# A change to a kernel

A Trainium2 kernel in Tile. Each change is traced through the code before it is run; then its result is given, and at the end why.

## The inputs

From the reference program:

~~~python
D_MODEL = 1024
BATCH = 1
SEQ = 256
DEPTH = 4
CHUNK = 64
Q_BLOCK = 128
N_MIXERS = 3
RMS_EPS = 1e-6
DA_HEADS = D_MODEL // 128
DA_HEAD_DIM = 64
DA_V_DIM = 2 * DA_HEAD_DIM
ROPE_THETA = 500000.0
ROPE_DIM = DA_HEAD_DIM // 4
CONV_KERNEL = 31
GDN_K_HEADS = D_MODEL // 128
GDN_V_HEADS = 2 * GDN_K_HEADS
GDN_HEAD_DIM = 128
GDN_CONV = 4
GDN_KEY_DIM = GDN_K_HEADS * GDN_HEAD_DIM
GDN_VAL_DIM = GDN_V_HEADS * GDN_HEAD_DIM
GDN_IN_DIM = 2 * GDN_KEY_DIM + 2 * GDN_VAL_DIM + 2 * GDN_V_HEADS
D_FF = 256 * ((8 * D_MODEL // 3 + 255) // 256)
FFN_CONV = 3
N_ATTN = (DEPTH + 2) // 3
N_CONVM = (DEPTH + 1) // 3
N_GDN = DEPTH // 3
kernel_name = "hybrid_diffattn_conformer_gdn_trunk"
~~~

The reference program's inputs, by name, type and shape:

~~~text
x: float32 [1, 256, 1024]
positions: int32 [1, 256]
norm_mix: float32 [4, 1024]
norm_ffn: float32 [4, 1024]
norm_final: float32 [1024]
attn_w_qkv: float32 [2, 1024, 3072]
attn_lambda: float32 [2, 4, 64]
attn_subln: float32 [2, 128]
attn_w_o: float32 [2, 1024, 1024]
conv_w_in: float32 [1, 1024, 2048]
conv_b_in: float32 [1, 2048]
conv_dw: float32 [1, 31, 1024]
conv_dw_b: float32 [1, 1024]
conv_ln_g: float32 [1, 1024]
conv_ln_b: float32 [1, 1024]
conv_w_out: float32 [1, 1024, 1024]
conv_b_out: float32 [1, 1024]
gdn_w_in: float32 [1, 1024, 6176]
gdn_conv: float32 [1, 4, 4096]
gdn_a_log: float32 [1, 16]
gdn_dt_bias: float32 [1, 16]
gdn_norm: float32 [1, 128]
gdn_w_o: float32 [1, 2048, 1024]
ffn_w_in: float32 [4, 1024, 5632]
ffn_dw: float32 [4, 3, 5632]
ffn_dw_b: float32 [4, 5632]
ffn_w_out: float32 [4, 2816, 1024]
~~~

## The kernel

This version passes the check below. Parts that the changes do not touch are left out, as marked.

~~~python
import math
from contextlib import ExitStack
import concourse.bass as bass
import concourse.tile as tile
from concourse import mybir
from concourse._compat import with_exitstack
F32 = mybir.dt.float32
F32R = mybir.dt.float32r
I32 = mybir.dt.int32
AF = mybir.ActivationFunctionType
ALU = mybir.AluOpType
AX = mybir.AxisListType
D = 1024
S = 256
P = 128
KC = D // P
DFF = 2816
NP_ = DFF // P
HEADS = 8
VH = 16
RMS_EPS = 1e-6
LN_EPS = 1e-5
SUB_EPS = 1e-5
L2_EPS = 1e-6
ROPE_THETA = 500000.0
DEPTH = 4
RB = 5
N_RAW = 5
PE_TAPS = 11
PE_TAPS_LAST = 12
POOL_TAPS = 5
LAG = 2
TAIL = 4
WAIT = {"ba": 2, "ba1": 2, "ba2": 1, "ba3": 1, "k0": 2, "k": 1, "q0": 2, "q": 1, "v": 2,
        "x0": 31, "xn": 2, "x": 1, "x1": 1, "t": 1, "t1": 1, "m0": 1, "m1": 1, "m2": 1, "m3": 1,
        "s0": 1, "s1": 1, "s2": 1, "s3": 1, "s4": 2, "s5": 1}
def lambda_init_fn(layer):
    return 0.8 - 0.6 * math.exp(-0.3 * layer)
class Cols:
    def __init__(self):
        self.n = 0
        self.at = {}
    def add(self, name, n):
        self.at[name] = self.n
        self.n += n
    def __getitem__(self, name):
        return self.at[name]
COLS = Cols()
# ... lines 49 to 64 left out
C_ID, C_LE, C_GT, C_ONE, C_HALF = 0, P, 2 * P, 3 * P, 3 * P + P
N_CONST = C_HALF + 16
def gdn_order():
    order = [("k", i) for i in range(8)] + [("z", i) for i in range(16)]
    order += [("v", i) for i in range(16)]
    for g in range(4):
        order += [("q", 2 * g), ("q", 2 * g + 1)]
        if g > 1:
            order += [("o", 2 * g - 4), ("o", 2 * g - 3)]
    order += [("o", i) for i in range(4, VH - TAIL)]
    return order
@with_exitstack
def trunk(ctx: ExitStack, tc: tile.TileContext, xT, pos, wst, wba, params, consts, rows, lamp, out, layers=None, mark=None):
    nc = tc.nc
    ve, ac, gp, pe = nc.vector, nc.scalar, nc.gpsimd, nc.tensor
    layers = layers or [(i, j) for i in range(DEPTH) for j in (0, 1)]
    const = ctx.enter_context(tc.tile_pool(name="const", bufs=1))
    resid = ctx.enter_context(tc.tile_pool(name="resid", bufs=1))
    wpool = ctx.enter_context(tc.tile_pool(name="wpool", bufs=1))
    small = ctx.enter_context(tc.tile_pool(name="small", bufs=2))
    wk = ctx.enter_context(tc.tile_pool(name="wk", bufs=4, space=bass.MemoryType.PSUM))
    accp = ctx.enter_context(tc.tile_pool(name="accp", bufs=1, space=bass.MemoryType.PSUM))
    def bank(name="ps"):
        return wk.tile([P, 512], F32, name=name, tag="wk")
    h = resid.tile([P, KC, S], F32, name="h")
    hsrc = xT.rearrange("(k p) t -> p k t", p=P)
    prm = const.tile([P, COLS.n], F32, name="prm")
    nsplit = COLS["conv_b_in"]
    nc.sync.dma_start(out=prm[:, :nsplit], in_=params[:, :nsplit])
    cst = const.tile([P, N_CONST], F32, name="cst")
    rw = const.tile([P, 32], F32, name="rw")
    class Stream:
        def __init__(self):
            self.done = 0
            self.raw = None
            self.units = {}
            self.total = wst.shape[0]
        def upto(self, k, parts=1):
            n = 1024 // parts
            while self.done <= min(k, self.total - 1):
                u = self.done
                src = wpool.tile([P, 1024], F32, name="wraw", tag="wraw", bufs=N_RAW)
                hi = wpool.tile([P, 1024], F32R, name="whi", tag="whi", bufs=RB)
                lo = wpool.tile([P, 1024], F32R, name="wlo", tag="wlo", bufs=RB)
                for q in range(parts):
                    nc.sync.dma_start(out=src[:, q * n:(q + 1) * n], in_=wst[u, :, q * n:(q + 1) * n])
                for q in range(parts):
                    qs = slice(q * n, (q + 1) * n)
                    ac.copy(hi[:, qs], src[:, qs])
                    ve.tensor_tensor(lo[:, qs], src[:, qs], hi[:, qs].bitcast(F32), ALU.subtract)
                self.units[u] = (hi, lo)
                self.done += 1
        def take(self, first, n=1):
            self.upto(first + RB - 1)
            got = [self.units[first + i] for i in range(n)]
            return got
    st = Stream()
    pos_unit = [0]
    def nxt(n=1):
        got = st.take(pos_unit[0], n)
        pos_unit[0] += n
        return got
    ident = cst[:, C_ID:C_ID + P]
    tri_le = cst[:, C_LE:C_LE + P]
    tri_gt = cst[:, C_GT:C_GT + P]
# ... lines 130 to 132 left out
    def col(name, i):
        c = COLS[name] + i
        return prm[:, c:c + 1]
    def bc(ap, n):
        return ap.unsqueeze(1).to_broadcast([ap.shape[0], n, ap.shape[1]])
    def bcl(ap, n):
        return ap.unsqueeze(2).to_broadcast([ap.shape[0], ap.shape[1], n])
    xh = resid.tile([P, KC, S], F32R, name="xh")
    xl = resid.tile([P, KC, S], F32R, name="xl")
    rs_bc = resid.tile([P, S], F32, name="rs_bc")
    rs_tok = resid.tile([P, 2], F32, name="rs_tok")
    state = {}
    def norm_bank(b, gname, goff):
        norm_split(b, gname, goff)
        norm_sq(b)
    def norm_split(b, gname, goff):
        for f in (2 * b, 2 * b + 1):
            g = col(gname, goff + f)
            ac.activation(xh[:, f], h[:, f], AF.Identity, scale=g)
            ve.scalar_tensor_tensor(xl[:, f], h[:, f], g, xh[:, f].bitcast(F32), ALU.mult, ALU.subtract)
    def norm_sq(b):
        hb = h[:, 2 * b:2 * b + 2]
        if b == 0:
            state["sq"] = small.tile([P, 2, S], F32, name="sqacc", tag="sqacc", bufs=1)
            state["sqs"] = [state["sq"]]
            ac.activation(state["sq"], hb, AF.Square)
        else:
            sq = small.tile([P, 2, S], F32, name="sq", tag="sq", bufs=1)
            ac.activation(sq, hb, AF.Square)
            if b == 3:
                state["sqs"].append(sq)
            else:
                ve.tensor_tensor(state["sq"], state["sq"], sq, ALU.add)
    def token_rstd(ps, eps, dst):
        t = small.tile([P, 2], F32, name="ms", tag="ms")
        ve.tensor_scalar(t, ps, eps, None, ALU.add)
        gp.tensor_tensor(dst, t, neg_half[:, 0:2], ALU.pow)
    def row_bc(src, dst=None):
        ps = bank("psr")
        for tb in range(2):
            pe.matmul(ps[:, tb * P:(tb + 1) * P], src[:, tb:tb + 1].to_broadcast([P, P]), ident, start=True, stop=True)
        if dst is None:
            return ps[:, 0:S]
        ac.copy(dst, ps[:, 0:S])
    def norm_stat():
        ps = bank("psn")
        for n, sq in enumerate(state["sqs"]):
            for tb in range(2):
                for f in range(2):
                    pe.matmul(ps[:, tb:tb + 1], sq[:, f, tb * P:(tb + 1) * P], ones_n[:, 0:1], start=(n == 0 and tb == 0 and f == 0), stop=(n == 1 and tb == 1 and f == 1))
        token_rstd(ps[:, 0:2], RMS_EPS, rs_tok)
    def split_act(pool, a, name, bufs):
        hi = pool.tile(list(a.shape), F32R, name=name + "h", tag=name + "h", bufs=bufs)
        lo = pool.tile(list(a.shape), F32R, name=name + "l", tag=name + "l", bufs=bufs)
        ac.copy(hi, a)
        ve.tensor_tensor(lo, a, hi.bitcast(F32), ALU.subtract)
        return hi, lo
    def mm3(o, w, x, start, stop):
        pe.matmul(o, w[0], x[0], start=start, stop=False)
        pe.matmul(o, w[0], x[1], start=False, stop=False)
        pe.matmul(o, w[1], x[0], start=False, stop=stop)
    def feat_proj(o, unit):
        wh, wl = (u.rearrange("p (k f) -> p k f", k=KC) for u in unit)
        for k in range(KC):
            mm3(o, (wh[:, k], wl[:, k]), (xh[:, k], xl[:, k]), k == 0, k == KC - 1)
    def pair_proj(ps, units):
        ws = [[u.rearrange("p (k f) -> p k f", k=KC) for u in unit] for unit in units]
        for k in range(KC):
            for n, (wh, wl) in enumerate(ws):
                o = ps[:, n * S:(n + 1) * S]
                pe.matmul(o, wh[:, k], xh[:, k], start=(k == 0 and n == 0), stop=False)
                pe.matmul(o, wh[:, k], xl[:, k], start=False, stop=False)
                pe.matmul(o, wl[:, k], xh[:, k], start=False, stop=(k == KC - 1 and n == 1))
    class Out:
        def __init__(self, n, bias=None):
            self.acc = [accp.tile([P, 2, S], F32, name=f"acc{b}", tag=f"acc{b}") for b in range(4)]
            self.n = n
            self.done = [0] * 4
            self.bias = bias
        def add(self, b, unit, a):
            wh, wl = (u.rearrange("p (b f) -> p b f", b=KC) for u in unit)
            i = self.done[b]
            for f in range(2):
                fb = 2 * b + f
                mm3(self.acc[b][:, f], (wh[:, fb], wl[:, fb]), a, i == 0 and f == 0, False)
            self.done[b] += 1
        def drain(self, b):
            hb = h[:, 2 * b:2 * b + 2]
            if self.bias is None:
                ve.tensor_tensor(hb, self.acc[b], hb, ALU.add)
            else:
                for f in range(2):
                    ve.scalar_tensor_tensor(h[:, 2 * b + f], self.acc[b][:, f], col(self.bias, 2 * b + f), h[:, 2 * b + f], ALU.add, ALU.add)
        def finish(self, acts, after):
            for b in range(4):
                wh, wl = (u.rearrange("p (q f) -> p q f", q=TAIL) for u in nxt()[0])
                for q, a in enumerate(acts):
                    for f in range(2):
                        fs = slice(f * P, (f + 1) * P)
                        mm3(self.acc[b][:, f], (wh[:, q, fs], wl[:, q, fs]), a, False, q == TAIL - 1 and f == 1)
                self.drain(b)
                after(b)
    def drive(main, sides, flags):
        while main:
            if all(n in flags for n in main[0][0]):
                main.pop(0)[1]()
            for sd in list(sides):
                sd[0] -= 1
                if sd[0] <= 0:
                    try:
                        sd[0] = next(sd[1])
                    except StopIteration:
                        sides.remove(sd)
    def ffn(i, after):
        with ExitStack() as es:
            pool = es.enter_context(tc.tile_pool(name=f"ffn{i}", bufs=3))
# ... lines 249 to 251 left out
            def up_proj(p):
                ps = bank("psu")
                if p == 0:
                    pair_proj(ps, nxt(2))
                    norm_stat()
                    return ps
                for gv in range(2):
                    feat_proj(ps[:, gv * S:(gv + 1) * S], nxt()[0])
                    if p == 1 and gv == 0:
                        row_bc(rs_tok, rs_bc)
                return ps
            def up_act(p, ps):
                s = pool.tile([P, 2, S], F32, name="fs")
                ve.tensor_tensor(s, ps.rearrange("p (g t) -> p g t", g=2), bc(rs_bc, 2), ALU.mult)
                y = pool.tile([P, 2, S], F32, name="fy")
                for gv in range(2):
                    c = (i * NP_ + p) * 6 + gv * 3
                    ac.activation(y[:, gv], s[:, gv], AF.Identity, scale=col("ffn_dw", c + 2), bias=col("ffn_dw_b", (i * NP_ + p) * 2 + gv))
                for j in (1, 2):
                    for gv in range(2):
                        c = (i * NP_ + p) * 6 + gv * 3
                        ve.scalar_tensor_tensor(y[:, gv, j:], s[:, gv, :S - j], col("ffn_dw", c + 2 - j), y[:, gv, j:], ALU.mult, ALU.add)
                sg = pool.tile([P, S], F32, name="fsg")
                ac.activation(sg, y[:, 0], AF.Silu)
                a = pool.tile([P, S], F32, name="fa")
                ve.tensor_tensor(a, sg, y[:, 1], ALU.mult)
                acts[p] = split_act(pool, a, "fact", 8)
            def down(p):
                u = nxt()[0]
                for b in range(4):
                    o.add(b, u, acts[p])
            for step in ffn_order():
                if step[0] == "up":
                    pss[step[1]] = up_proj(step[1])
                    if step[1] == 0:
                        continue
                    for p in ((0, 1) if step[1] == 1 else (step[1],)):
                        up_act(p, pss.pop(p))
                elif step[0] == "down":
                    down(step[1])
                else:
                    o.finish([acts[p] for p in range(step[1], NP_)], after)
    def rope_tables(rp, rope_c, rope_s):
        pos_i = rp.tile([P, S], I32, name="pos_i")
        nc.sync.dma_start(out=pos_i, in_=pos.to_broadcast([P, S]))
        ang = rp.tile([P, S], F32, name="ang")
        ve.tensor_copy(ang, pos_i)
        ve.tensor_scalar(ang, ang, col("inv", 0), None, ALU.mult)
        kk = rp.tile([P, S], F32, name="kk")
        magic = 12582912.0
        for big in (4096.0, 1.0):
# ... lines 303 to 309 left out
            ve.tensor_scalar(kk, ang, 1.0 / (2.0 * math.pi * big), magic, ALU.mult, ALU.add)
            ve.tensor_scalar(kk, kk, magic, None, ALU.subtract)
            for c in parts:
                ve.scalar_tensor_tensor(ang, kk, -c * big, ang, ALU.mult, ALU.add)
        pi = 3.1415925
        ve.tensor_scalar(ang, ang, pi, -pi, ALU.min, ALU.max)
        ve.scalar_tensor_tensor(kk, ang, -1.0, ang, ALU.mult, ALU.min)
        ve.tensor_scalar(kk, kk, math.pi / 2.0, None, ALU.add)
        ac.activation(rope_c, kk, AF.Sin)
        ac.activation(rope_s, ang, AF.Sin)
        ve.tensor_scalar(rope_s, rope_s, col("sgn", 0), None, ALU.mult)
    def attn(i, j, after):
        li = lambda_init_fn(i)
        with ExitStack() as es:
            pool = es.enter_context(tc.tile_pool(name=f"attn{i}", bufs=2))
            one = es.enter_context(tc.tile_pool(name=f"attn1{i}", bufs=1))
            cosr = one.tile([P, S], F32, name="cosr")
            sinr = one.tile([P, S], F32, name="sinr")
            rope_tables(one, cosr, sinr)
            v = one.tile([P, 2, D], F32, name="v")
            subl = one.tile([P, 1], F32, name="subl")
            ve.tensor_scalar(subl, col("subln", j), 1.0 - li, None, ALU.mult)
            lp = one.tile([P, 4, 64], F32, name="lp")
            nc.sync.dma_start(out=lp.rearrange("p a b -> p (a b)"), in_=lamp[j:j + 1].to_broadcast([P, 256]))
            lpp = one.tile([P, 2, 64], F32, name="lpp")
            lpv = lp.rearrange("p (a b) d -> p a b d", b=2)
            ve.tensor_tensor(lpp, lpv[:, :, 0], lpv[:, :, 1], ALU.mult)
            lsum = one.tile([P, 2], F32, name="lsum")
            ve.tensor_reduce(lsum, lpp, AX.X, ALU.add)
            lexp = one.tile([P, 2], F32, name="lexp")
            ac.activation(lexp, lsum, AF.Exp)
            nlam = one.tile([P, 1], F32, name="nlam")
# ... lines 342 to 346 left out
            def vproj(half, q):
                def main():
# ... lines 349 to 351 left out
                    wh, wl = (u.rearrange("p (k f) -> p k f", k=2) for u in nxt()[0])
                    for tb in range(2):
                        ts = slice(tb * P, (tb + 1) * P)
                        for k2 in range(2):
                            k = 2 * q + k2
                            mm3(pv[tb], (xh[:, k, ts], xl[:, k, ts]), (wh[:, k2], wl[:, k2]), k == 0, k == KC - 1)
                    if half == 0 and q == 2:
                        norm_stat()
                    if q == 3:
                        if half == 0:
                            row_bc(rs_tok, rs_bc)
                            ve.tensor_tensor(cosr, cosr, rs_bc, ALU.mult)
                            ve.tensor_tensor(sinr, sinr, rs_bc, ALU.mult)
                        for tb in range(2):
                            ac.activation(v[:, tb, half * 512:(half + 1) * 512], pv[tb], AF.Copy, scale=rs_tok[:, tb:tb + 1])
                        flags.add(("v", half))
                return main
            def qk(hd, z):
                def main():
# ... lines 371 to 376 left out
                    raw = pool.tile([P, 2, S], F32, name="qkraw")
                    ac.copy(raw.rearrange("p a t -> p (a t)"), ps)
                    sh = pool.tile([P, 2, S], F32, name="qksh")
                    ve.stream_shuffle(sh.rearrange("p a t -> p (a t)"), raw.rearrange("p a t -> p (a t)"), list(range(8, 16)) + list(range(8)) + list(range(16, 32)))
                    ve.tensor_tensor(sh, sh, bc(sinr, 2), ALU.mult)
                    rot = pool.tile([P, 2, S], F32, name="qkrot", bufs=3)
                    ve.tensor_tensor(rot, raw, bc(cosr, 2), ALU.mult)
                    ve.tensor_tensor(rot, rot, sh, ALU.add)
                    sides.append([3, core(hd, rot)])
                return main
            def core(hd, rot):
                def cbank(name, n):
                    if hd < HEADS // 2:
                        return accp.tile([P, 512], F32, name=name, tag=f"acc{n}")
                    return bank(name)
                def tiny(name, *shape):
                    return pool.tile([P, *shape], F32, name=name, bufs=6)
                pss = [accp.tile([P, 512], F32, name="psc", tag=f"acc{m}") for m in range(2)]
# ... lines 395 to 402 left out
                pr = pool.tile([P, 2, 2, S], F32, name="pr", bufs=5)
                for m in range(2):
                    ve.memset(pss[m][0:64].rearrange("p (a b) -> p a b", b=S)[:, :, 64:128], -1e30)
                    for qb in range(2):
                        ve.tensor_reduce(mx[:, qb, m:m + 1], pss[m][:, qb * P:(2 * qb + 1) * P], AX.X, ALU.max)
                ve.tensor_scalar(nmx, mx, -0.125, None, ALU.mult)
                for m in range(2):
                    for qb in range(2):
                        nk = (qb + 1) * P
                        ac.activation(pr[:, qb, m, 0:nk], pss[m][:, qb * P:qb * P + nk], AF.Exp, bias=nmx[:, qb, m:m + 1], scale=0.125, accum_out=sums[:, qb, m:m + 1])
                rs = tiny("rsum", 2, 2)
                ve.reciprocal(rs, sums)
                cc = tiny("cc", 2)
                ve.scalar_tensor_tensor(cc, sums[:, :, 0], nlam, rs[:, :, 1], ALU.mult, ALU.mult)
                for qb in range(2):
                    nk = (qb + 1) * P
# ... lines 419 to 423 left out
                for qb in range(2):
                    for kb in range(qb + 1):
                        n = (qb + kb) * P
                        pe.transpose(out=pt[:, n:n + P], in_=pr[:, qb, 0, kb * P:(kb + 1) * P], identity=ident)
                at = pool.tile([P, 3, P], F32, name="at")
                ac.copy(at.rearrange("p a q -> p (a q)"), pt[:, 0:384])
# ... lines 430 to 435 left out
                os = pool.tile([P, 2, P], F32, name="os")
                for qb in range(2):
                    ac.activation(os[:, qb], po[:, qb * P:(qb + 1) * P], AF.Square, scale=rs[:, qb, 0:1], accum_out=ss[:, qb:qb + 1])
                t = tiny("st", 2)
                ve.tensor_scalar(t, ss, 1.0 / P, SUB_EPS, ALU.mult, ALU.add)
                gp.tensor_tensor(t, t, neg_half[:, 0:2], ALU.pow)
                sc = tiny("sc", 2)
                ve.tensor_tensor(sc, t, rs[:, :, 0], ALU.mult)
                for qb in range(2):
                    ac.activation(os[:, qb], po[:, qb * P:(qb + 1) * P], AF.Copy, scale=sc[:, qb:qb + 1])
                yield 1
                pT = cbank("poT", 2)
                for qb in range(2):
                    pe.transpose(out=pT[:, qb * P:(qb + 1) * P], in_=os[:, qb], identity=ident)
                oh = pool.tile([P, S], F32R, name="oh", bufs=HEADS)
                ol = pool.tile([P, S], F32R, name="ol", bufs=HEADS)
                ac.activation(oh, pT[:, 0:S], AF.Identity, scale=subl)
                ve.scalar_tensor_tensor(ol, pT[:, 0:S], subl, oh.bitcast(F32), ALU.mult, ALU.subtract)
                acts[hd] = (oh, ol)
                flags.add(("o", hd))
            def down(hd):
                def main():
                    if hd == 0:
                        store["out"] = Out(HEADS)
                    u = nxt()[0]
                    for b in range(4):
                        store["out"].add(b, u, acts[hd])
                return main
            def fin():
                store["out"].finish([acts[hd] for hd in range(HEADS - TAIL, HEADS)], after)
            main = [((), vproj(0, q)) for q in range(4)]
            main += [((), qk(hd, z)) for hd in range(HEADS) for z in range(2)]
            main += [((), vproj(1, q)) for q in range(4)]
            main += [((("o", hd),), down(hd)) for hd in range(HEADS - TAIL)]
            main.append((tuple(("o", hd) for hd in range(HEADS)), fin))
            drive(main, sides, flags)
    def conformer(after):
        with ExitStack() as es:
            pool = es.enter_context(tc.tile_pool(name="cf", bufs=2))
            one = es.enter_context(tc.tile_pool(name="cf1", bufs=1))
            c = one.tile([P, KC, S], F32, name="cc")
            psum = accp.tile([P, 512], F32, name="psum", tag="acc0")
            ptok = accp.tile([P, 512], F32, name="ptok", tag="acc1")
            m0 = one.tile([P, S], F32, name="m0")
            us = {}
            sqs = {}
            def glu(b):
                ps = bank("pcu")
                if b == 0:
                    pair_proj(ps, nxt(2))
                    norm_stat()
                    us[0] = ps
                    return
                for gv in range(2):
                    feat_proj(ps[:, gv * S:(gv + 1) * S], nxt()[0])
                    if b == 1 and gv == 0:
                        row_bc(rs_tok, rs_bc)
                if b == 1:
                    glu_act(0, us.pop(0))
                glu_act(b, ps)
            def glu_act(b, ps):
                s = pool.tile([P, 2, S], F32, name="cs")
                ve.tensor_tensor(s, ps.rearrange("p (g t) -> p g t", g=2), bc(rs_bc, 2), ALU.mult)
                sg = pool.tile([P, S], F32, name="csg")
                ac.activation(sg, s[:, 1], AF.Sigmoid, bias=col("conv_b_in", KC + b))
                u = pool.tile([P, 30 + S], F32, name="cu", bufs=3)
                gp.memset(u[:, 0:30], 0.0)
                ve.scalar_tensor_tensor(u[:, 30:], s[:, 0], col("conv_b_in", b), sg, ALU.add, ALU.mult)
                us[b] = u
            def conv(b):
# ... lines 506 to 508 left out
                for n, j in enumerate(range(npe)):
                    dg = pool.tile([P, P], F32, name="dg", bufs=6)
# ... lines 511 to 517 left out
                ya, yc = (pool.tile([P, S], F32, name=f"cy{n}") for n in range(2))
                acc = accp.tile([P, 2, S], F32, name="cyp", tag=f"acc{2 + b % 2}")
                def tap(j, out, y, op=ALU.add):
                    ve.scalar_tensor_tensor(out, u[:, j:j + S], col("conv_dw", b * 31 + j), y, ALU.mult, op)
                ac.activation(ya, u[:, 30:], AF.Identity, scale=col("conv_dw", b * 31 + 30), bias=col("conv_dw_b", b))
                ac.activation(yc, u[:, 29:29 + S], AF.Copy, scale=col("conv_dw", b * 31 + 29))
                for j in range(npe, npo):
                    t = pool.tile([P, S], F32, name="ct", bufs=3)
# ... lines 526 to 540 left out
            def shift():
                pm = bank("pm0")
                pe.matmul(pm[:, 0:S], ones_n, c[:, 0], start=True, stop=True)
                ac.activation(m0, pm[:, 0:S], AF.Copy, scale=float(KC))
            def square(b):
                if b < 2:
                    ve.tensor_tensor(c[:, b], c[:, b], m0, ALU.subtract)
                sqs[b] = pool.tile([P, S], F32, name="csq", bufs=3)
                ac.activation(sqs[b], c[:, b], AF.Square)
            def stat(b):
# ... lines 551 to 557 left out
                if b == KC - 2:
                    row = one.tile([1, 512], F32, name="crow")
# ... lines 560 to 574 left out
            st4 = one.tile([P, 4], F32, name="cst4")
            mm = one.tile([P, 2], F32, name="cmm")
            tk = one.tile([P, 2], F32, name="ctk")
# ... lines 578 to 588 left out
            for b in range(KC):
                nrm = pool.tile([P, S], F32, name="cnrm")
                ve.tensor_tensor(nrm, c[:, b], pr[:, 0:S], ALU.mult)
                ve.tensor_tensor(nrm, nrm, pr[:, S:2 * S], ALU.subtract)
                a = pool.tile([P, S], F32, name="ca")
# ... lines 594 to 600 left out
    def gdn(after):
        NS = 32
        with ExitStack() as es:
            one = es.enter_context(tc.tile_pool(name="gd1", bufs=1))
            pool = es.enter_context(tc.tile_pool(name="gdw", bufs=2))
            LU = one.tile([P, NS, P], F32, name="LU")
            D0 = one.tile([P, NS, P], F32, name="D0")
            kT = one.tile([P, HEADS, S], F32, name="kT")
            v = one.tile([P, 2, VH, P], F32, name="gv")
            zs = one.tile([P, 2, VH, P], F32, name="zs")
# ... lines 611 to 614 left out
            def w2k(tag, *shape, dt=F32, src=None, bufs=2):
                n = 1
                for d in shape:
                    n *= d
                t = (src or pool).tile([P, 512], dt, name=tag, tag=tag, bufs=bufs)[:, 0:n]
                if len(shape) == 2:
                    t = t.rearrange("p (a b) -> p a b", b=shape[1])
                return t
            def tiny(name, *shape):
                return one.tile([P, *shape], F32, name=name)
            def two(x):
                return x.unsqueeze(3).to_broadcast([P, 2, x.shape[2], 2])
            def q4(ps):
                return ps.rearrange("p (a b) -> p a b", a=4)
            def flat(x):
                return x.rearrange("p a b -> p (a b)")
# ... lines 631 to 636 left out
            def ba_main():
                wb = one.tile([P, KC * 32], F32, name="wb")
# ... lines 639 to 649 left out
            def ba_chain():
# ... lines 651 to 678 left out
                for half in range(2):
                    for q in (2 * half, 2 * half + 1):
                        for c in range(2):
# ... lines 682 to 684 left out
                            ps = accp.tile([P, 512], F32, name="pE", tag=f"acc{t}")
# ... lines 686 to 689 left out
                    yield WAIT["ba3"]
            def conv(src, base, dst, act=True):
                s = w2k("wA", 2, S)
                ve.tensor_tensor(s, src, bc(rs_bc, 2), ALU.mult)
                y = w2k("wB", 2, S) if dst is None else dst
                for n in range(2):
                    ac.activation(y[:, n], s[:, n], AF.Identity, scale=col("gdn_conv", (base + n) * 4 + 3))
                for j in (1, 2, 3):
                    for n in range(2):
                        ve.scalar_tensor_tensor(y[:, n, j:], s[:, n, :S - j], col("gdn_conv", (base + n) * 4 + 3 - j), y[:, n, j:], ALU.mult, ALU.add)
                if act:
                    ac.activation(y, y, AF.Silu)
                return y
            def proj(kind, n):
                def main():
# ... lines 705 to 717 left out
                    if kind == "k":
                        dst = kT[:, n - 1:n + 1]
                        conv(ps.rearrange("p (g t) -> p g t", g=2), 8 + n - 1, dst, False)
                        sides.append([WAIT["k0"], k_post(n - 1)])
                    elif kind == "v":
                        for r in range(2):
                            ac.copy(flat(v[:, r, n - 1:n + 1]), ps[:, r * S:(r + 1) * S])
                        flags.add(("raw", n // 2))
                    else:
                        qT = store["gsc"].tile([P, 2, S], F32, name="qT", bufs=3)
# ... lines 728 to 731 left out
            def square(x):
                sq = w2k("wC", 2, S)
                ac.activation(sq, x, AF.Square)
                return sq
            def sumsq(sq, ps):
                for n in range(2):
                    for tb in range(2):
                        pe.matmul(ps[:, 2 * tb + n:2 * tb + n + 1], sq[:, n, tb * P:(tb + 1) * P], one_col, start=True, stop=True)
            def k_post(kh):
                hs = slice(kh, kh + 2)
# ... lines 742 to 749 left out
                ssk = tiny(f"ssk{kh}", 2, 2)
                ve.tensor_scalar(flat(ssk), ps, L2_EPS, None, ALU.add)
                rk = tiny(f"rk{kh}", 2, 2)
                gp.tensor_tensor(flat(rk), flat(ssk), neg_half[:, 0:4], ALU.pow)
# ... lines 754 to 762 left out
                gm = w2k("wD", 4, P)
                ve.tensor_tensor(gm, q4(ps), bc(tri_le, 4), ALU.mult)
                for n in range(2):
                    for c in range(2):
# ... lines 767 to 771 left out
            def v_chain():
                while "X0" not in flags:
                    yield 1
                pend = None
                for m in range(HEADS + 1):
                    while m < HEADS and ("raw", m) not in flags:
                        yield 1
                    if m < HEADS:
                        vT = conv(v[:, :, 2 * m:2 * m + 2].rearrange("p a b c -> p a (b c)"), 16 + 2 * m, None)
                    if pend is not None:
                        n, x = pend
                        pt = bank("pvt")
                        for tb in range(2):
                            for r in range(2):
                                pe.transpose(out=pt[:, (2 * tb + r) * P:(2 * tb + r + 1) * P], in_=x[:, r, tb * P:(tb + 1) * P], identity=ident)
                        for tb in range(2):
                            ac.activation(flat(v[:, tb, n:n + 2]), pt[:, tb * S:(tb + 1) * S], AF.Copy, scale=rinv[:, tb, n // 2:n // 2 + 1])
                        flags.add(("v", n // 4, n % 4 // 2))
                    pend = (2 * m, vT)
                    yield WAIT["v"]
            def zproj(n):
                def main():
                    gq, q = n // 4, n % 4
                    if q == 0:
                        store["z"] = [accp.tile([P, 512], F32, name="pz", tag=f"acc{2 + tb}") for tb in range(2)]
                    psz = store["z"]
                    wh, wl = (u.rearrange("p (k f) -> p k f", k=2) for u in nxt()[0])
                    for tb in range(2):
                        ts = slice(tb * P, (tb + 1) * P)
                        for k2 in range(2):
                            k = 2 * q + k2
                            mm3(psz[tb], (xh[:, k, ts], xl[:, k, ts]), (wh[:, k2], wl[:, k2]), k == 0, k == KC - 1)
                    if q == 3:
                        for tb in range(2):
                            ac.activation(flat(zs[:, tb, 4 * gq:4 * gq + 4]), psz[tb], AF.Silu, scale=rs_tok[:, tb:tb + 1])
                        flags.add(("z", gq))
                return main
            def tri_chain():
# ... lines 810 to 812 left out
                tri = es2.enter_context(tc.tile_pool(name="gtri", bufs=1))
                Ls = tri.tile([P, 32, 32], F32, name="Ls")
                X = tri.tile([P, 32, 32], F32, name="X")
                T2 = tri.tile([P, NS, 64], F32, name="T2")
# ... lines 817 to 823 left out
                for j in range(31):
                    n, m = 31 - j, j + 1
                    tmp = tri.tile([P, 512], F32, name="ltmp", tag="l2k", bufs=2)
# ... lines 827 to 842 left out
                def l1a(g16):
                    py = bank("py")
                    for s in range(2):
                        r0, r1 = 64 * s, 64 * s + 32
                        for n in range(16):
                            sy = g16 * 16 + n
                            pe.matmul(py[r1:r1 + 32, 32 * n:32 * n + 32], LU[r0:r0 + 32, sy, r1:r1 + 32], T2[r0:r0 + 32, sy, 0:32], start=True, stop=True)
                    ysb = tri.tile([P, 512], F32, name="ysb", tag="l2k", bufs=2).rearrange("p (a b) -> p a b", b=32)
                    for s in range(2):
                        r1 = 64 * s + 32
                        ac.activation(flat(ysb[r1:r1 + 32]), py[r1:r1 + 32], AF.Copy, scale=-1.0)
                    return ysb
                def l1b(g16, ysb):
# ... lines 856 to 869 left out
                def l2a(g8):
                    py = bank("py2")
                    for n in range(8):
                        sy = g8 * 8 + n
                        pe.matmul(py[64:128, 64 * n:64 * n + 64], LU[0:64, sy, 64:128], T2[0:64, sy], start=True, stop=True)
                    ysb = tri.tile([P, 512], F32, name="ysb2", tag="l2k", bufs=2).rearrange("p (a b) -> p a b", b=64)
                    ac.activation(flat(ysb[64:128]), py[64:128], AF.Copy, scale=-1.0)
                    return ysb
                def l2b(g8, ysb):
                    pu = bank("pu2")
                    for n in range(8):
                        sy = g8 * 8 + n
                        pe.matmul(pu[0:64, 64 * n:64 * n + 64], ysb[64:128, n], LU[64:128, sy, 64:128], start=True, stop=True)
                    ac.copy(LU[0:64, g8 * 8:g8 * 8 + 8, 64:128], pu[0:64].rearrange("p (a b) -> p a b", b=64))
# ... lines 884 to 900 left out
                store["gsc"] = es.enter_context(tc.tile_pool(name="gsc", bufs=2))
                flags.add("T")
            def q_post(n, qT):
# ... lines 904 to 907 left out
                ssq = tiny(f"ssq{n}", 2, 2)
                ve.tensor_scalar(flat(ssq), pss[:, 0:4], L2_EPS, None, ALU.add)
                gp.tensor_tensor(flat(ssq), flat(ssq), neg_half[:, 0:4], ALU.pow)
                rqs = tiny(f"rqs{n}", 2, 4)
                ve.tensor_scalar(rqs.rearrange(v4, r=2), two(ssq), P ** -0.5, None, ALU.mult)
                rq2 = tiny(f"rq2{n}", 2, 4)
                ve.scalar_tensor_tensor(rq2, rqs, 1.0 / P, rqs, ALU.mult, ALU.mult)
# ... lines 915 to 920 left out
                am = w2k("wD", 4, P)
                ve.tensor_tensor(am, q4(ps), bc(tri_le, 4), ALU.mult)
                for m in range(2):
                    for c in range(2):
                        s0 = c * VH + 2 * (n + m)
                        ve.tensor_tensor(D0[:, s0:s0 + 2], bc(am[:, 2 * m + c], 2), D0[:, s0:s0 + 2], ALU.mult)
                yield 1
                pkt = bank("pkt")
                for m in range(2):
                    pe.transpose(out=pkt[:, m * P:(m + 1) * P], in_=kT[:, n + m, 0:P], identity=ident)
                ac.copy(kT[:, n:n + 2, 0:P], pkt[:, 0:S].rearrange("p (a b) -> p a b", a=2))
                flags.add(("q", n // 2))
            acts = {}
            def gate(c, hg, src):
                rqs, rq2 = store["rq", hg // 4]
                ss = small.tile([P, 4], F32, name="gss", tag="gss")
                junk = w2k("wC", 4, P)
                for n in range(4):
                    ac.activation(junk[:, n], src[:, n], AF.Square, accum_out=ss[:, n:n + 1])
                t = small.tile([P, 4], F32, name="gtt", tag="gtt")
                ve.tensor_tensor(t, ss, rq2[:, c], ALU.mult)
                ve.tensor_scalar(t, t, RMS_EPS, None, ALU.add)
                gp.tensor_tensor(t, t, neg_half[:, 0:4], ALU.pow)
                sc2 = small.tile([P, 4], F32, name="gs2", tag="gs2")
                ve.tensor_tensor(sc2, t, rqs[:, c], ALU.mult)
                for n in range(4):
                    ve.scalar_tensor_tensor(zs[:, c, hg + n], src[:, n], sc2[:, n:n + 1], zs[:, c, hg + n], ALU.mult, ALU.mult)
            def scan(i):
                hg = 4 * i
# ... lines 950 to 955 left out
                for n in range(4):
                    pe.matmul(pv[:, n * P:(n + 1) * P], LU[:, hg + n], v[:, 0, hg + n], start=True, stop=True)
                vn = w2k("wE", 4, P, src=sc_, bufs=3)
                ve.tensor_tensor(vn, q4(pv), bcl(sj[:, 0, hs], P), ALU.mult)
                vne = w2k("wC", 4, P)
                for n in range(4):
                    ac.activation(vne[:, n], vn[:, n], AF.Copy, scale=eg[:, 1, 0, hg + n:hg + n + 1])
                yield WAIT["s0"]
                pS = bank("pS")
# ... lines 965 to 979 left out
                for m in range(2):
                    pe.matmul(pq[:, m * S:(m + 1) * S], qT[:, m, P:S], flat(St[:, 2 * m:2 * m + 2]), start=True, stop=True)
                qS = w2k("wE", 4, P, src=sc_, bufs=3)
                for n in range(4):
                    ac.activation(qS[:, n], pq[:, n * P:(n + 1) * P], AF.Copy, scale=eg[:, 0, 1, hg + n:hg + n + 1])
                yield WAIT["s2"]
                flags.add(("s", i))
                pv = bank("pv1")
                for n in range(4):
                    pe.matmul(pv[:, n * P:(n + 1) * P], LU[:, VH + hg + n], v[:, 1, hg + n], start=True, stop=True)
                vn = w2k("wE", 4, P, src=sc_, bufs=3)
                ve.tensor_tensor(vn, q4(pv), bcl(sj[:, 1, hs], P), ALU.mult)
                yield WAIT["s3"]
# ... lines 993 to 998 left out
                for m in range(2):
# ... lines 1000 to 1002 left out
                    for r in range(2):
                        for tb in range(2):
                            pe.transpose(out=pt[:, (2 * r + tb) * P:(2 * r + tb + 1) * P], in_=zs[:, tb, hg + 2 * m + r], identity=ident)
                    oh = sc_.tile([P, 2, S], F32R, name="goh", bufs=2)
                    ol = sc_.tile([P, 2, S], F32R, name="gol", bufs=2)
                    pt3 = pt.rearrange("p (a b) -> p a b", a=2)
                    gcol = col("gdn_norm", 0)
                    ac.activation(oh, pt3, AF.Identity, scale=gcol)
                    ve.scalar_tensor_tensor(ol, pt3, gcol, oh.bitcast(F32), ALU.mult, ALU.subtract)
                    for r in range(2):
                        acts[hg + 2 * m + r] = (oh[:, r], ol[:, r])
                    flags.add(("o", i, m))
                    yield WAIT["s5"]
            def down(n):
                def main():
                    if "out" not in store:
                        store["out"] = Out(VH)
                    u = nxt()[0]
                    for b in range(4):
                        store["out"].add(b, u, acts[n])
                    flags.add(("d", n))
                return main
            def fin():
                store["out"].finish([acts[n] for n in range(VH - TAIL, VH)], after)
            main = []
            steps = {"k": proj, "v": proj, "q": proj, "z": zproj, "o": down}
            needs = {"q": lambda n: ("T",), "o": lambda n: (("o", n // 4, n % 4 // 2),)}
            for kind, n in gdn_order():
                step = steps[kind](kind, n) if steps[kind] is proj else steps[kind](n)
                main.append((needs[kind](n) if kind in needs else (), step))
            main.append(((("o", 3, 1),), fin))
            sides += [[1, tri_chain()], [1, v_chain()]] + [[1, scan(i)] for i in range(4)]
            drive(main, sides, flags)
    def names(k):
        if k >= len(layers):
            return "norm_final", 0
        i, s = layers[k]
        return ("norm_ffn" if s else "norm_mix"), i * KC
    def after_of(k):
        nm, off = names(k + 1)
        def last(b):
            norm_sq(b)
            for f in (2 * b, 2 * b + 1):
                ac.activation(h[:, f], h[:, f], AF.Identity, scale=col(nm, f))
        return last if k + 1 == len(layers) else lambda b: norm_bank(b, nm, off)
    warm = small.tile([P, P], F32, name="warm", tag="warm", bufs=1)
    ve.memset(warm, 0.0)
    ac.copy(small.tile([P, 1], F32, name="warm1", tag="warm1", bufs=1), warm[:, 0:1])
    ps = bank("psw")
    for n in range(3):
        pe.matmul(ps.rearrange("p (a b) -> p a b", a=4), warm, bc(warm, 4), start=True, stop=True)
    nm, off = names(0)
    for b in range(4):
        nc.sync.dma_start(out=h[:, 2 * b:2 * b + 2], in_=hsrc[:, 2 * b:2 * b + 2])
        norm_split(b, nm, off)
        st.upto(b, 2 if b == 0 else 1)
        norm_sq(b)
    nc.sync.dma_start(out=cst, in_=consts)
    st.upto(4)
    nc.sync.dma_start(out=rw, in_=rows.to_broadcast([P, 32]))
    nc.sync.dma_start(out=prm[:, nsplit:], in_=params[:, nsplit:])
    for k, (i, s) in enumerate(layers):
        if mark:
            mark(nc, (i, s))
        if s:
            ffn(i, after_of(k))
        elif i % 3 == 0:
            attn(i, i // 3, after_of(k))
        elif i % 3 == 1:
            conformer(after_of(k))
        else:
            gdn(after_of(k))
    norm_stat()
    rs = row_bc(rs_tok)
    od = out.rearrange("(k p) t -> p k t", p=P)
    for b in range(4):
        hb = h[:, 2 * b:2 * b + 2]
        ve.tensor_tensor(hb, hb, bc(rs, 2), ALU.mult)
        nc.sync.dma_start(out=od[:, 2 * b:2 * b + 2], in_=hb)
def ffn_order():
    order = []
    last = NP_ - TAIL
    for p in range(NP_):
        order.append(("up", p))
        c = (p - 1 - LAG) // 2
        if p % 2 == 1 and c >= 0 and p < NP_ - 3:
            order += [("down", 2 * c), ("down", 2 * c + 1)]
    done = sum(1 for o in order if o[0] == "down")
    order += [("down", p) for p in range(done, last)]
    order.append(("finish", last))
    return order
def pack(inp, layers=None):
    import numpy as np
    layers = layers or [(i, j) for i in range(DEPTH) for j in (0, 1)]
    a = {k: np.asarray(v) for k, v in inp.items()}
    units = []
    def feat(w):
        return w.reshape(KC, P, P).transpose(1, 0, 2).reshape(P, 1024)
    def tok(w):
        return w.reshape(2, P, 512).transpose(1, 0, 2).reshape(P, 1024)
    def outs(w):
        n = w.shape[0] // P
        tail = w[(n - TAIL) * P:].reshape(TAIL, P, 4, 256).transpose(2, 1, 0, 3).reshape(4, P, 1024)
        return [w[b * P:(b + 1) * P] for b in range(n - TAIL)] + list(tail)
    for i, s in layers:
        if s:
            wi, wo = a["ffn_w_in"][i], outs(a["ffn_w_out"][i])
            for step in ffn_order():
                if step[0] == "up":
                    p = step[1]
                    for gv in range(2):
                        c = gv * DFF + p * P
                        units.append(feat(wi[:, c:c + P]))
                elif step[0] == "down":
                    units.append(wo[step[1]])
                else:
                    units += wo[step[1]:]
        elif i % 3 == 0:
            w, wo = a["attn_w_qkv"][i // 3], a["attn_w_o"][i // 3]
            def vhalf(half):
                return [tok(w[q * 256:(q + 1) * 256, 2048 + half * 512:2048 + (half + 1) * 512]) for q in range(4)]
# ... lines 1124 to 1130 left out
        elif i % 3 == 1:
# ... lines 1132 to 1136 left out
            units += outs(wo)
        else:
            w, wo = a["gdn_w_in"][i // 3], a["gdn_w_o"][i // 3]
            wo = outs(wo)
            for kind, n in gdn_order():
                if kind == "o":
                    units.append(wo[n])
                elif kind == "z":
                    c = 4096 + (n // 4) * 512
                    q = n % 4
                    units.append(tok(w[q * 256:(q + 1) * 256, c:c + 512]))
                else:
                    c = {"q": 0, "k": 1024, "v": 2048}[kind] + n * P
                    units.append(feat(w[:, c:c + P]))
            units += wo[VH - TAIL:]
    wst = np.stack(units)
    wba = a["gdn_w_in"][0][:, 6144:6176].reshape(KC, P, 32).transpose(1, 0, 2).reshape(P, KC * 32)
    prm = np.zeros((P, COLS.n), np.float32)
    def put(name, x):
        x = x.reshape(-1, P)
        prm[:, COLS[name]:COLS[name] + x.shape[0]] = x.T
    put("norm_mix", a["norm_mix"])
# ... lines 1159 to 1162 left out
    put("conv_b_in", a["conv_b_in"][0])
    put("conv_dw", a["conv_dw"][0].reshape(31, KC, P).transpose(1, 0, 2))
    put("conv_dw_b", a["conv_dw_b"][0])
    put("conv_ln_g", a["conv_ln_g"][0])
    put("conv_ln_b", a["conv_ln_b"][0])
    put("conv_b_out", a["conv_b_out"][0])
    put("gdn_conv", a["gdn_conv"][0].reshape(4, 32, P).transpose(1, 0, 2))
    put("ffn_dw", a["ffn_dw"].reshape(DEPTH, 3, 2, NP_, P).transpose(0, 3, 2, 1, 4))
    put("ffn_dw_b", a["ffn_dw_b"].reshape(DEPTH, 2, NP_, P).transpose(0, 2, 1, 3))
    half = 8
    inv = np.power(np.float32(ROPE_THETA), -np.arange(half, dtype=np.float32) * np.float32(2.0) / np.float32(16))
    d = np.arange(P) % 64
    prm[:, COLS["inv"]] = np.where(d < 16, inv[d % 8], 0.0)
    prm[:, COLS["sgn"]] = np.where(d < 8, -1.0, 1.0)
    cst = np.zeros((P, N_CONST), np.float32)
    r = np.arange(P)
    cst[:, C_ID:C_ID + P] = np.eye(P)
    cst[:, C_LE:C_LE + P] = r[:, None] <= r[None, :]
    cst[:, C_GT:C_GT + P] = r[:, None] > r[None, :]
    cst[:, C_ONE:C_ONE + P] = 1.0 / D
    cst[:, C_HALF:] = -0.5
    rows = np.concatenate([a["gdn_dt_bias"], a["gdn_a_log"]], axis=1)
    return {
        "xT": np.ascontiguousarray(a["x"][0].T),
        "pos": a["positions"].reshape(1, S),
        "wst": wst,
        "wba": np.ascontiguousarray(wba),
        "params": prm,
        "consts": cst,
        "rows": np.ascontiguousarray(rows),
        "lamp": np.ascontiguousarray(a["attn_lambda"].reshape(2, 256)),
    }
def kernel(**inputs):
    import numpy as np
    import concourse.bacc as bacc
    from concourse.bass_utils import run_bass_kernel_spmd
    arrays = pack(inputs)
    nc = bacc.Bacc("TRN2", target_bir_lowering=False, num_devices=1)
    aps = {k: nc.dram_tensor(k, v.shape, mybir.dt.from_np(v.dtype), kind="ExternalInput").ap() for k, v in arrays.items()}
    out = nc.dram_tensor("out", (D, S), F32, kind="ExternalOutput").ap()
    with tile.TileContext(nc) as tc:
        trunk(tc, **aps, out=out)
    r = run_bass_kernel_spmd(nc, [arrays], core_ids=[0])
    return np.ascontiguousarray(r.results[0]["out"].T).reshape(1, S, D)
~~~

## The check

Each version is built for the chip and then run in the instruction-level simulator with its race detector on. The run must end, and the outputs must be finite and agree with the reference within bounds. A version can fail by a data race, a semaphore race, a deadlock, NaN or inf, wrong values, a read of memory that it has not written, or a refusal by the build. The simulator fills memory that was never written with NaN and refuses most reads of bytes that still belong to an earlier tile. Tile gives a tile its slot at its first write; tiles of one tag take their slots in the order in which the code first writes them, while other ready work may be reordered; a deadlock over slots is found when the kernel is built.

## Change 1, to the kernel above

~~~diff
--- before.py
+++ after.py
@@ -167,12 +167,10 @@
         t = small.tile([P, 2], F32, name="ms", tag="ms")
         ve.tensor_scalar(t, ps, eps, None, ALU.add)
         gp.tensor_tensor(dst, t, neg_half[:, 0:2], ALU.pow)
-    def row_bc(src, dst=None):
+    def row_bc(src, dst):
         ps = bank("psr")
         for tb in range(2):
             pe.matmul(ps[:, tb * P:(tb + 1) * P], src[:, tb:tb + 1].to_broadcast([P, P]), ident, start=True, stop=True)
-        if dst is None:
-            return ps[:, 0:S]
         ac.copy(dst, ps[:, 0:S])
     def norm_stat():
         ps = bank("psn")
@@ -1038,12 +1036,20 @@
             return "norm_final", 0
         i, s = layers[k]
         return ("norm_ffn" if s else "norm_mix"), i * KC
+    def to_rows(b):
+        for tb in range(2):
+            for f in (2 * b, 2 * b + 1):
+                pe.transpose(out=state["rows"][tb][b // 2][:, f % 4 * P:(f % 4 + 1) * P], in_=h[:, f, tb * P:(tb + 1) * P], identity=ident)
     def after_of(k):
         nm, off = names(k + 1)
         def last(b):
             norm_sq(b)
             for f in (2 * b, 2 * b + 1):
                 ac.activation(h[:, f], h[:, f], AF.Identity, scale=col(nm, f))
+            if b == 0:
+                state["rows"] = [[bank("prow") for _ in range(2)] for _ in range(2)]
+            else:
+                to_rows(b - 1)
         return last if k + 1 == len(layers) else lambda b: norm_bank(b, nm, off)
     warm = small.tile([P, P], F32, name="warm", tag="warm", bufs=1)
     ve.memset(warm, 0.0)
@@ -1073,12 +1079,17 @@
         else:
             gdn(after_of(k))
     norm_stat()
-    rs = row_bc(rs_tok)
-    od = out.rearrange("(k p) t -> p k t", p=P)
-    for b in range(4):
-        hb = h[:, 2 * b:2 * b + 2]
-        ve.tensor_tensor(hb, hb, bc(rs, 2), ALU.mult)
-        nc.sync.dma_start(out=od[:, 2 * b:2 * b + 2], in_=hb)
+    to_rows(3)
+    od = out.rearrange("(a p) d -> p a d", p=P)
+    with tc.tile_pool(name="fin", bufs=4) as fp:
+        for n in range(2):
+            for tb in range(2):
+                y = fp.tile([P, 512], F32, name="fo")
+                if tb == 0:
+                    ac.activation(y, state["rows"][tb][n], AF.Copy, scale=rs_tok[:, tb:tb + 1])
+                else:
+                    ve.tensor_scalar(y, state["rows"][tb][n], rs_tok[:, tb:tb + 1], None, ALU.mult)
+                nc.sync.dma_start(out=od[:, tb, n * 512:(n + 1) * 512], in_=y)
 def ffn_order():
     order = []
     last = NP_ - TAIL
@@ -1199,8 +1210,8 @@
     arrays = pack(inputs)
     nc = bacc.Bacc("TRN2", target_bir_lowering=False, num_devices=1)
     aps = {k: nc.dram_tensor(k, v.shape, mybir.dt.from_np(v.dtype), kind="ExternalInput").ap() for k, v in arrays.items()}
-    out = nc.dram_tensor("out", (D, S), F32, kind="ExternalOutput").ap()
+    out = nc.dram_tensor("out", (S, D), F32, kind="ExternalOutput").ap()
     with tile.TileContext(nc) as tc:
         trunk(tc, **aps, out=out)
     r = run_bass_kernel_spmd(nc, [arrays], core_ids=[0])
-    return np.ascontiguousarray(r.results[0]["out"].T).reshape(1, S, D)
+    return r.results[0]["out"].reshape(1, S, D)
~~~

### Trace

1. The diff, hunk by hunk.
 - `row_bc` makes `dst` mandatory and drops the branch that returned `ps[:, 0:S]`.
 - `to_rows(b)` is new: four PE transposes per call, from `h` into `state["rows"][tb][b // 2]`, columns `f % 4 * P`.
 - `last(b)` in `after_of`: at b == 0 it makes four `bank("prow")` tiles (PSUM pool `wk`, tag `wk`); at b = 1, 2, 3 it calls `to_rows(b - 1)`.
 - The tail: after `norm_stat()` comes `to_rows(3)`, then a pool `fin` with `bufs=4` holds `fo` tiles [128, 512] F32. ACT fills them for tb 0 and DVE for tb 1, each scaled by `rs_tok`; four stores follow.
 - `out` becomes (S, D) and the host transpose goes.

2. `row_bc` callers. The printed calls are `row_bc(rs_tok, rs_bc)` in `ffn`, `attn` and `glu`, all with a destination. The one call without, `rs = row_bc(rs_tok)`, is removed by the same diff. Calls in left-out lines cannot be checked; nothing printed uses the returned value.

3. `to_rows` indices. For b = 0, f = 0, 1: bank index 0, columns 0:128 and 128:256. For b = 1, f = 2, 3: bank index 0, columns 256:384 and 384:512. For b = 2, f = 4, 5: bank index 1, columns 0:256. For b = 3: bank index 1, columns 256:512. With two values of tb, the four tiles are each filled completely by four transposes. The input `h[:, f, tb*128:(tb+1)*128]` is features by tokens, so the output is tokens by features, the layout wanted for rows of (S, D). Operands are F32 with an F32 identity into an F32 bank, and one transpose writes 128 columns inside one 2 KiB bank.

4. Do four transposes in one bank damage each other's data? The Trainium skill's PSUM page says a first-matmul flag clears bits and not data, and that four 128x128 transposes packed in a bank are fine because nothing accumulates. The columns are disjoint. This closes.

5. Is `h` final when transposed? `last(b)` writes `ac.activation(h[:, f], h[:, f], AF.Identity, scale=col(nm, f))` for bank b, and `to_rows(b)` comes one call later. The PE read depends on the ACT write through the tile `h`, and Tile tracks it. `norm_sq(b)` reads `h` before the scale, as the statistic needs. `cst`, which holds `ident`, was loaded at the start. Closed.

6. Slots of tag `wk`. The pool is `wk = ctx.enter_context(tc.tile_pool(name="wk", bufs=4, space=bass.MemoryType.PSUM))`, and `bank` always uses `tag="wk"`. Thus four slots exist for every `bank(...)` tile. The `accp` pool has its own tags, and four accumulators of one bank each plus four `wk` banks make all 8 banks. No ninth bank stands behind them.

7. First writes in code order over the last layer's `finish`, which runs `self.drain(b)` then `after(b)` for b = 0..3:
 - b = 0: the four tiles are named by `tile()`; none is written, so no slot is taken yet.
 - b = 1: `to_rows(0)` first-writes `rows[0][0]` and `rows[1][0]`. Two slots, once the earlier `psu` tiles release theirs.
 - b = 2: `to_rows(1)` writes the same two tiles.
 - b = 3: `to_rows(2)` has `b // 2 == 1`, so it first-writes `rows[0][1]` and `rows[1][1]`. Slots three and four.
 After `finish`, all four `wk` slots belong to `prow` tiles.

8. Who takes a slot next? The tail calls `norm_stat()`, whose first line is `ps = bank("psn")`, then `pe.matmul(ps[:, tb:tb + 1], ...)` writes it. That is a fifth tile of tag `wk`, first-written after the four `prow` tiles in code order. Question: can one of the four be freed before that matmul?
 - `rows[0][0]` is last read by `ac.activation(y, state["rows"][tb][n], AF.Copy, scale=rs_tok[:, tb:tb + 1])`, at n = 0, tb = 0.
 - `rows[1][0]` is last read by `ve.tensor_scalar(y, state["rows"][tb][n], rs_tok[:, tb:tb + 1], None, ALU.mult)`, at n = 0, tb = 1.
 - `rows[0][1]` and `rows[1][1]` still need `to_rows(3)` and their own reads at n = 1.
 Each of the four final reads takes `rs_tok` as scale, a release needs all accessors, and so every release stands after the `rs_tok` of this norm.

9. Where does that `rs_tok` come from? `token_rstd(ps[:, 0:2], RMS_EPS, rs_tok)` reads `psn`: DVE adds eps into `ms`, and GpSimd writes `rs_tok` by `pow`. The read-after-write on `rs_tok` orders the four evacuations behind it. Hence: `psn` needs a slot, a slot needs an evacuation, an evacuation needs `rs_tok`, and `rs_tok` needs `psn`. The circle is closed.

10. Could reordering escape it? The `psn` matmuls need the squares, ready only after `norm_sq(3)`; `to_rows(2)` precedes them in the code. Tiles of one tag are first written in code order, so `psn` cannot get its slot ahead of `rows[1][1]`. Had `norm_stat` come before the second pair's first write, only two slots would be held; the printed order places `to_rows(2)` inside `last(3)`, before `norm_stat()`. The old tail held only `psn` and then one `psr`, so no such circle existed there.

11. Remaining places. Pool `fin` takes 4 x 2 KiB per partition after the last `ffn` pool has closed; its `ExitStack` ends with `ffn`. ACT and DVE may read PSUM and write SBUF, and both scales are [P, 1] slices of F32. The DRAM view `od[:, tb, n * 512:(n + 1) * 512]` covers rows tb*128..tb*128+127 and 512 columns, so the four stores tile (256, 1024) exactly. The host reshape of (S, D) to (1, S, D) needs no transpose. No second fault appears.

12. Weighing. Values, layout, bounds and operand legality close. The fault is the slot count: four `prow` tiles fill all four `wk` slots and the fifth, `psn`, must produce the scalar by which they are drained. It does not depend on timing, and a deadlock over slots is found while building, before any value is computed. The forecast is a deadlock.

Verdict before the run: it deadlocks (chance of passing: 3 in 100).

### Result

The version deadlocked.

~~~text
DeadlockException: Deadlock detected!
Tile psn_17567 (needed by I-17568, InstMatmult from kernel.py::180) is waiting for a slot of tag 'wk' of pool 'wk' (bufs=4); all of that tag's slots are held by prow_17461, prow_17462, prow_17463, prow_17464.
If the tiles on a line above must be live at the same time, raise bufs= for their tag or give some of them another tag.
  line 1214, in kernel: with tile.TileContext(nc) as tc:
~~~

## Trying a fix

Step 9 found this circle: `psn_17567` waits at the `norm_stat` matmul for a slot of tag `wk`, held by `prow_17461` to `prow_17464`. A repair must give `psn` a bank outside `wk`; tag `acc0` is free after `drain(0)`, whose read needs no `rs_tok`.

~~~diff
--- before.py
+++ after.py
@@ -173,6 +173,7 @@
             pe.matmul(ps[:, tb * P:(tb + 1) * P], src[:, tb:tb + 1].to_broadcast([P, P]), ident, start=True, stop=True)
         ac.copy(dst, ps[:, 0:S])
-    def norm_stat():
-        ps = bank("psn")
+    def norm_stat(ps=None):
+        if ps is None:
+            ps = bank("psn")
         for n, sq in enumerate(state["sqs"]):
             for tb in range(2):
@@ -1079,5 +1080,5 @@
         else:
             gdn(after_of(k))
-    norm_stat()
+    norm_stat(accp.tile([P, 512], F32, name="psn", tag="acc0"))
     to_rows(3)
     od = out.rearrange("(a p) d -> p a d", p=P)
~~~

The final `psn` takes the one slot of `acc0`, released by the residual add of `drain(0)`, so `rs_tok` no longer depends on a `prow` release. The four `prow` tiles fill `wk` exactly, and nothing follows them there. The new tile has the size of the accumulator, so PSUM stays at eight banks. A fault in the later evacuation or stores, hidden by the failed build, is the remaining small risk. Chance of passing: 93 in 100.

The patched version passed the check.

The run confirms that the build finds slots for every tile and that the values agree; the patched version was not run on a chip. The patch cures the fault, keeps the change whole and adds no order: the squares already follow `drain(0)`. The try's "must give `psn` a bank outside `wk`" is too strict: with `to_rows(2)` moved after `norm_stat()`, `psn` would take the third slot of `wk` and give it back after the read in `token_rstd`, which needs no `prow` release.

## Why change 1 failed

The deciding rule is one slot per live tile of a tag, taken at the first write and given back only after the last use; the slot at the first write and the order of the first writes come from the check's own text, and the message names the four tiles that still hold the slots. Before change 1 the last layer left nothing in `wk` that waited for the final `rs_tok`: the tail held `psn` there, and then `psr`.

On a chip. The build stops while the instructions are being ordered, so no program exists and nothing reaches a chip.

The trace in hindsight. The forecast was right. Steps 7 to 9 decided it and hold: the count of four tiles in four slots, the releases behind the scaled reads, and the circle through `token_rstd`. Step 10 rightly shut the escape by reordering, but only its code-order reason carries. Its first reason is false of the four `psn` matmuls at `n == 0`: they read `state["sq"]`, complete after `norm_sq(2)`, so only those at `n == 1` wait for `norm_sq(3)`. The transposes' layout, the `fin` pool and the row stores, judged sound in steps 3, 4 and 11, are borne out in the simulator by the patched version, which keeps those lines. Step 2 left open any `row_bc` call in left-out lines; the patched version keeps the mandatory `dst` and passes.

To carry over. When a change keeps tiles of one tag live until some value arrives, count the slots of that tag and check whether the computation of that value itself first-writes another tile of the same tag after they are all taken.
